# A change to a kernel

A Trainium2 kernel in Tile. Each change is traced through the code before it is run; then its result is given, and at the end why.

## The inputs

From the reference program:

~~~python
D_MODEL = 1024
BATCH = 1
SEQ = 512
DEPTH = 2
N_HEADS = 16
HEAD_DIM = D_MODEL // N_HEADS
N_KV_HEADS = 4
GROUP = N_HEADS // N_KV_HEADS
ROT_DIM = HEAD_DIM // 4
ROPE_THETA = 500000.0
WINDOW = 128
BLOCK = 128
CONV_WIDTH = D_MODEL
CONV_K = 3
D_FF = -(-8 * D_MODEL // (3 * 256)) * 256
Q_W = N_HEADS * HEAD_DIM
KV_W = N_KV_HEADS * HEAD_DIM
IN_COLS = Q_W + 2 * KV_W + 3 * CONV_WIDTH + 2 * D_MODEL
RMS_EPS = 1e-6
NEG_INF = -1e30
DEPTH_2 = 1
HEAD_DIM_2 = 64
N_MIXERS = 4
N_HEADS_TOTAL = D_MODEL // HEAD_DIM_2
HPM = N_HEADS_TOTAL // N_MIXERS
GW = HPM * HEAD_DIM_2
MIX_WIDTH = GW * N_MIXERS
DIFF_QK_DIM = HEAD_DIM_2 // 2
D_FF_2 = 2816
CONV_WIDTH_2 = 3
NUM_BUCKETS = 32
MAX_EXACT = NUM_BUCKETS // 2
MAX_DISTANCE = 128
N_BIAS_HEADS = 2 * HPM
Q_BLOCK = 128
CMP_LEN = 32
CMP_STRIDE = 16
SEL_LEN = 64
N_SEL = 16
WINDOW_2 = 512
FORCED_SCORE = 1.0e4
NEG = -1.0e30
EPS = 1e-6
P_IN = sum(SPLIT_SIZES)
_drawn_inputs = setup_inputs
def setup_inputs(seed=0):
    out = dict(first_inputs(seed))
    for name, value in second_inputs(seed + 1).items():
        if name != "x":
            out[name + "_2"] = value
    return out
def setup_inputs(seed=0):
    import zlib
    import numpy as np
    out = dict(_drawn_inputs(seed))
    spreads = {}
    factors = {'attn_sink': 8.0,
     'rel_bias_2': 4.963,
     'ada_b_2': 5.37,
     'norm_mix_g_2': 8.0,
     'norm_ffn_g_2': 8.0,
     'diff_qnorm_g_2': 8.0,
     'diff_knorm_g_2': 8.0,
     'diff_lambda_2': 29.287,
     'diff_subln_g_2': 51.162,
     'fox_qnorm_g_2': 8.0,
     'fox_knorm_g_2': 8.0,
     'fox_b_f_2': 47.147,
     'nsa_qnorm_g_2': 8.0,
     'nsa_knorm_g_2': 8.0,
     'nsa_pe_2': 3.017,
     'ffn_conv_b_2': 24.115}
    for name, (base, spread) in spreads.items():
        noise = np.random.default_rng([zlib.crc32(name.encode()), seed]).standard_normal(out[name].shape)
        drawn = base * np.exp(spread * noise) if base else spread * noise
        out[name] = __import__('jax').numpy.asarray(drawn.astype(out[name].dtype))
    for name, factor in factors.items():
        out[name] = (out[name] * factor).astype(out[name].dtype)
    return out
~~~

## The kernel

This version passes the check below. Parts that the changes do not touch are left out, as marked.

~~~python
import math
from contextlib import ExitStack
import numpy as np
import concourse.bass as bass
import concourse.tile as tile
from concourse import mybir
F32 = mybir.dt.float32
F32R = mybir.dt.float32r
AF = mybir.ActivationFunctionType
OP = mybir.AluOpType
P = 128
T = 512
D = 1024
NB = 8
# ... lines 15 to 17 left out
HD = 64
FF = 2816
NF = FF // P
# ... lines 21 to 24 left out
U = 1024
HV = ((0, 256), (256, 512))
def col_layout():
    off, lay = 0, {}
    def add(name, n):
        nonlocal off
        lay[name] = (off, n)
# ... lines 32 to 59 left out
def down_units(w):
    t = w.reshape(NF, P, NB, P).transpose(2, 0, 1, 3).reshape(NF, 8, P, P)
    return t.transpose(0, 2, 1, 3).reshape(NF, P, U)
def pack(inp):
# ... lines 64 to 82 left out
    aq, ak, av, bq, bk, bv, bf, cq, ck, cv, dq, dkc, dvc, dks, dvs, dkw, dvw, dg = (
# ... lines 84 to 101 left out
    lay, nc_ = col_layout()
    cols = np.zeros((P, nc_), np.float32)
# ... lines 104 to 117 left out
    rows = lambda v, n: np.tile(np.asarray(v).reshape(-1), n)[:, None]
# ... lines 119 to 141 left out
    sel = np.zeros((P, 4, 352), np.float32)
# ... lines 143 to 157 left out
    ct, st = np.ones((HD, T), np.float32), np.zeros((HD, T), np.float32)
    ct[0:8], ct[8:16] = c, c
    st[0:8], st[8:16] = -s, s
    rope = np.stack([np.tile(ct, (2, 1)), np.tile(st, (2, 1))], axis=1).reshape(P, 2 * T)
    return {
        "w": np.concatenate(units, axis=0),
        "cols": cols,
# ... lines 165 to 168 left out
        "sel": sel.reshape(P, 4 * 352),
# ... lines 170 to 172 left out
        "ada": np.asarray(inp["ada_w_2"])[0].reshape(NB, P, 6, U).transpose(2, 0, 1, 3).reshape(48, P, U),
        "x": np.ascontiguousarray(np.asarray(inp["x"])[0].T.reshape(NB, P, T).transpose(1, 0, 2).reshape(P, NB * T)),
    }
class FM:
    def __init__(self, k, name, n, dt):
        self.k, self.name, self.n, self.dt = k, name, n, dt
        self.t = {}
    def __getitem__(self, i):
        j = i // 2
        if j not in self.t:
            self.t[j] = self.k.blk(f"{self.name}{j}", [P, 2, T], self.dt)
        return self.t[j][:, i % 2, :]
class Pair:
    def __init__(self, k, name, n):
# ... lines 187 to 206 stand in the diff
    def __init__(self, k, w):
        self.k, self.w = k, w
        self.nu = w.shape[0]
        self.raw = {}
        self.hl = {}
        self.loaded = 0
        self.cut = 0
        self.used = 0
    def load_to(self, n):
        while self.loaded < min(n, self.nu):
            u = self.loaded
            t = self.k.rawp.tile([P, U], F32, name=f"raw{u}", tag="raw")
# ... lines 219 to 221 left out
    def cut_to(self, n):
        nc = self.k.nc
        while self.cut < min(n, self.nu):
            u = self.cut
            self.load_to(u + 1)
            raw = self.raw.pop(u)
            hi = self.k.blk(f"wh{u}", [P, U], F32R)
            lo = self.k.blk(f"wl{u}", [P, U], F32R)
            nc.scalar.copy(hi, raw)
            nc.vector.tensor_sub(lo, raw, hi.bitcast(F32))
            self.hl[u] = (hi, lo)
            self.cut += 1
            self.load_to(u + 1 + self.RAW)
    def next(self, ahead=2):
        self.cut_to(self.used + 1 + ahead)
        r = self.hl.pop(self.used)
        self.used += 1
        return r
class Kern:
    def __init__(self, ctx, tc, a, out):
        self.tc, self.nc, self.a, self.out = tc, tc.nc, a, out
        self.cpool = ctx.enter_context(tc.tile_pool(name="cpool", bufs=1))
        self.blkp = ctx.enter_context(tc.tile_pool(name="blkp", bufs=self.NBLK))
        self.rawp = ctx.enter_context(tc.tile_pool(name="rawp", bufs=self.NRAW))
        self.tmpp = ctx.enter_context(tc.tile_pool(name="tmpp", bufs=self.NTMP))
        self.dramp = ctx.enter_context(tc.tile_pool(name="dramp", bufs=1, space=bass.MemoryType.DRAM))
        self.xhp = ctx.enter_context(tc.tile_pool(name="xhp", bufs=self.NXH))
        self.smp = ctx.enter_context(tc.tile_pool(name="smp", bufs=3))
        self.psp = ctx.enter_context(tc.tile_pool(name="psp", bufs=8, space=bass.MemoryType.PSUM))
        self.uid = 0
        self.cur_set, self.set_ins, self.set_users = None, None, []
        self.lay, self.ncol = col_layout()
        self.st = Stream(self, a["w"])
# ... lines 255 to 257 left out
    def blk(self, name, shape, dt):
        return self.blkp.tile(shape, dt, name=self.n(name), tag="blk")
    def tmp(self, name="tmp", dt=F32):
        return self.tmpp.tile([P, T], dt, name=self.n(name), tag="tmp")
    def half(self, name):
        return self.smp.tile([P, 256], F32, name=self.n(name), tag=name, bufs=self.HALF[name])
    HALF = {"tsq": 3, "Rp": 2}
    NBLK, NTMP, NXH, NRAW = 39, 5, 5, 3
    def small(self, name, shape, dt=F32, bufs=3):
        return self.smp.tile(shape, dt, name=self.n(name), tag=name, bufs=bufs)
    TAIL = 4
    NHF = 4
    NH3 = 4
# ... lines 271 to 280 stand in the diff
    CA = (3, 4)
    CYC = ("att", "att", "mm")
    cyc = 0
    def col(self, name, i):
        o, _ = self.lay[name]
        return self.cols[:, o + i:o + i + 1]
    def setup(self):
        nc = self.nc
        self.cols = self.cpool.tile([P, self.ncol], F32, name="cols")
        nc.sync.dma_start(self.cols[:, :NB], self.a["cols"][:, :NB])
        xin = self.a["x"].rearrange("p (j a t) -> p j a t", j=4, a=2)
        self.xsrc = [[xin[:, j, :, t0:t1] for j in range(4)] for t0, t1 in HV]
        self.xpre = {}
        self.st.load_to(1)
        for j in range(4):
            self.xpre[0, j] = self.xload(0, j)
        self.st.load_to(3)
        self.cst = self.cpool.tile([P, 520], F32, name="cst")
        nc.sync.dma_start(self.cst, self.a["consts"])
        nc.sync.dma_start(self.cols[:, NB:], self.a["cols"][:, NB:])
# ... lines 301 to 304 left out
        self.ones = self.cpool.tile([P, P], F32, name="ones")
        nc.vector.memset(self.ones, 1.0)
        self.mhalf = self.cpool.tile([P, 4], F32, name="mhalf")
        nc.vector.memset(self.mhalf, -0.5)
        self.R = self.cpool.tile([P, T], F32, name="R")
# ... lines 310 to 332 left out
        self.act(e, e, AF.Exp, scale=-1.0)
# ... lines 334 to 345 left out
        self.act(r, s, AF.Exp, scale=-0.5)
# ... lines 347 to 350 left out
    def rstd(self, acc, hv, acc_tail=None):
        parts = [acc[:, a, hv[0]:hv[1]] for a in range(2)] if len(acc.shape) == 3 else [acc[:, hv[0]:hv[1]]]
        parts += acc_tail if acc_tail else []
        pc = self.ps("pc")
# ... lines 355 to 357 left out
    def colsum(self, pc, a, first, last):
        for i in range(2):
            self.nc.tensor.matmul(pc[:, i:i + 1], a[:, i * P:(i + 1) * P], self.ones[:, 0:1], start=first and i == 0,
                                  stop=last and i == 1)
    def colroot(self, pc):
        v = self.small("rs_v", [P, 4])[:, :2]
        r = self.small("rs_r", [P, 4])[:, :2]
        self.nc.vector.tensor_scalar(v, pc[:, :2], 1.0 / D, EPS, op0=OP.mult, op1=OP.add)
        self.rstd_small(v, r, 2)
        return r
    def bcast(self, r, n=4):
# ... lines 369 to 373 left out
        pb = self.ps("pb")
        nc.tensor.matmul(pb[:, :n * P], self.ones, dg[:, :n * P], start=True, stop=True)
        return pb
    def add_sq(self, acc, src, first, eng):
# ... lines 378 to 380 left out
        else:
            sq = self.tmp("sq")
            if len(acc.shape) == 3:
                sq = sq.rearrange("p (a t) -> p a t", a=2)
# ... lines 385 to 388 left out
        nc.scalar.activation(hi, src, AF.Copy, scale=g)
        nc.vector.scalar_tensor_tensor(lo, src, g, hi.bitcast(F32), op0=OP.mult, op1=OP.subtract)
    def xload(self, hi, j):
        if (hi, j) in self.xpre:
            return self.xpre.pop((hi, j))
        t = self.xhp.tile([P, 2, 256], F32, name=self.n("xh"), tag="xh")
        self.nc.sync.dma_start(t, self.xsrc[hi][j])
        return t
    def xstore(self, t, hi, j):
        d = self.dramp.tile([P, 2, 256], F32, name=self.n("xd"))
        self.nc.sync.dma_start(d, t)
        self.xdst[hi][j] = d
    def cross(self, tail, chain, head, fin, early=0):
# ... lines 402 to 417 left out
    def chain1(self, i, pend, h, gname, acc2):
        nc = self.nc
        t0, t1 = HV[i]
        sl = slice(t0, t1)
        if pend:
            acc, mg, sqs = pend
            pb = self.bcast(self.rstd(acc, HV[i], sqs[i]), 2)
            Rp = self.half("Rp")
            nc.scalar.copy(Rp, pb[:, :256])
        def post():
            for j in range(4):
                xt = self.xload(i, j)
                if pend:
                    self.residual(xt, mg.t[j][:, :, sl], Rp, xt)
                for a in range(2):
                    kb = 2 * j + a
                    self.scaled_split(h.hi[kb][:, sl], h.lo[kb][:, sl], xt[:, a, :], self.col(gname, kb))
                self.add_sq(acc2[:, :, sl], xt, j == 0, nc.vector)
                if pend:
                    self.xstore(xt, i, j)
        return post
    def residual(self, out, m, Rp, x):
        nc = self.nc
        nc.vector.tensor_mul(m, m, Rp[:, None, :].to_broadcast([P, 2, 256]))
        nc.vector.tensor_add(out, x, m)
    def fin1(self, i, acc2, rs):
        t0, t1 = HV[i]
# ... lines 445 to 449 left out
    def mm_kb(self, ps, w, h, kb, first, last, wk=None, hv=(0, T)):
        nc = self.nc
        wk = kb if wk is None else wk
        sl = slice(wk * P, (wk + 1) * P)
        t = slice(*hv)
        nc.tensor.matmul(ps[:, t], w[0][:, sl], h.hi[kb][:, t], start=first, stop=False)
        nc.tensor.matmul(ps[:, t], w[0][:, sl], h.lo[kb][:, t], start=False, stop=False)
        nc.tensor.matmul(ps[:, t], w[1][:, sl], h.hi[kb][:, t], start=False, stop=last)
    def mblock(self, h):
        w = self.st.next()
        ps = self.ps()
        for kb in range(NB):
            self.mm_kb(ps, w, h, kb, kb == 0, kb == NB - 1)
        return ps
    def layers(self):
        tail = pend = None
        for l in range(DEPTH):
            tail, pend = self.layer(l, tail, pend)
        return tail, pend
    def layer(self, l, tail, pend):
# ... lines 470 to 473 left out
        head = Head(self, h, 3, seq=l == 0)
# ... lines 475 to 481 left out
        for kb in range(NB):
# ... lines 483 to 498 left out
        def rope(ps):
            t1, t2 = self.tmp("t1"), self.tmp("t2")
# ... lines 501 to 556 left out
        self.attend = True
        self.band_attention(l, Q, KH, KL, V, o, bg)
        self.attend = False
# ... lines 560 to 582 left out
        mg = FM(self, "mg", NB, F32)
        acc = self.tmp("acc")
        m0 = NB - self.TAIL
        for m in range(m0):
            self.post_evac(self.mblock(tp), acc, m, mg, self.col(f"g_post_mix{l}", m), 0, T)
        ws, pss, sqs = [], [], ([], [])
        def tail(i):
            t0, t1 = HV[i]
            for m in range(m0, NB):
                if i == 0:
                    ws.append(self.st.next(ahead=1))
                    pss.append(self.ps())
                ps = pss[m - m0]
                for kb in range(NB):
                    self.mm_kb(ps, ws[m - m0], tp, kb, kb == 0, kb == NB - 1, hv=HV[i])
                self.post_evac(ps, acc, m, mg, self.col(f"g_post_mix{l}", m), t0, t1, sqs[i])
        return self.ffn1(l, tail, (acc, mg, sqs))
    def tail_sq(self, src, acc, sqs, last):
        t = self.half("tsq")
        self.nc.scalar.activation(t, src, AF.Square)
        if last:
            sqs.append(t)
        else:
            self.nc.gpsimd.tensor_add(acc, acc, t)
    def post_evac(self, ps, acc, m, mg, g, t0, t1, sqs=None):
        nc = self.nc
        if sqs is None:
            self.add_sq(acc[:, t0:t1], ps[:, t0:t1], m == 0, nc.gpsimd)
        else:
            self.tail_sq(ps[:, t0:t1], acc[:, t0:t1], sqs, m == NB - 1)
        nc.scalar.activation(mg[m][:, t0:t1], ps[:, t0:t1], AF.Copy, scale=g)
    def ffn1(self, l, tail, pend):
        nc = self.nc
        h = Pair(self, "hf", NB)
        acc2 = self.blk("acc2", [P, 2, T], F32)
        head = Head(self, h, self.NHF)
        rs = {}
        self.cross(tail, lambda i: self.chain1(i, pend, h, f"g_pre_ffn{l}", acc2), head,
                   lambda i: self.fin1(i, acc2, rs), early=self.NHF)
        hid = Pair(self, "hid", NF)
        for i in range(NF):
            pg = head.ps.pop(0) if head.ps else self.mblock(h)
            g = self.tmp("gs")
            nc.vector.tensor_mul(g, pg, self.R)
            self.act(g, g, AF.Silu)
            nc.gpsimd.tensor_mul(g, g, self.R)
            pu = head.ps.pop(0) if head.ps else self.mblock(h)
# ... lines 630 to 660 stand in the diff
            t = m * NF + kb
            if t % 8 == 0 or t == 0:
                self.dw = self.st.next()
            w[t // 8] = self.dw
        return w
    def down_mm(self, ps, w, hid, m, hv):
# ... lines 667 to 681 stand in the diff
        PP, DEN, PT = {}, {}, {}
        sink0 = self.lay[f"sink{l}"][0]
        LO = [0, 0, P, 2 * P]
# ... lines 685 to 690 left out
        def S(h):
            g = h // 4
            PP[h] = (self.blk("pp", [P, U], F32), self.xtile("pp3"))
            m = self.small("at_m", [P, 4], bufs=6)
            sk = self.cols[:, sink0 + h:sink0 + h + 1]
            for i in range(4):
# ... lines 697 to 702 left out
                nc.vector.tensor_tensor_reduce(out=pslice(h, i), in0=ps[:, :n], in1=self.band[:, b0:b0 + n],
                                               scale=0.125, scalar=sk, op0=OP.add, op1=OP.max,
                                               accum_out=m[:, i:i + 1])
            nm = self.small("at_nm", [P, 4], bufs=6)
            nc.vector.tensor_scalar(nm, m, -1.0, None, op0=OP.mult)
            den = self.small("at_den", [P, 4], bufs=6)
            es = self.small("at_es", [P, 4], bufs=6)
            for i in range(4):
                self.act(pslice(h, i), pslice(h, i), AF.Exp, bias=nm[:, i:i + 1],
                                     accum_out=den[:, i:i + 1])
            self.act(es, nm, AF.Exp, bias=sk)
# ... lines 714 to 716 left out
            for i in range(4):
                nc.gpsimd.tensor_scalar(pslice(h, i), pslice(h, i), r[:, i:i + 1], 0.0, op0=OP.mult, op1=OP.add)
# ... lines 719 to 738 left out
        def O(h):
# ... lines 740 to 742 left out
            seq = [(0, 0, 256, 0), (3, 256, T, 0), (1, 0, 384, 1), (2, P, T, 2)]
# ... lines 744 to 768 left out
    def bias_tables(self):
        nc = self.nc
        oh = self.blk("oh", [33, 768], F32)
# ... lines 772 to 774 left out
        ohr = self.blk("ohr", [33, 768], F32R)
# ... lines 776 to 778 left out
        row = self.blk("row", [8, 640], F32)
        for c0, c1, c2 in ((0, 512, 512), (512, 768, 640)):
            ps = self.ps("tb")
            for i, t in enumerate(tabr):
                nc.tensor.matmul(ps[0:8, :c1 - c0], t, ohr[:, c0:c1], start=i == 0, stop=i == 1)
            nc.scalar.copy(row[:, c0:c2], ps[0:8, :c2 - c0])
        self.row_d = self.dramp.tile([8, 640], F32, name="row_d")
        nc.sync.dma_start(self.row_d, row)
        self.bias_d = self.dramp.tile([8, P, 640], F32, name="bias_d")
    def bias_copy(self, h):
        self.nc.sync.dma_start(self.bias_d[h], self.row_d[h:h + 1].to_broadcast([P, 640]))
    def load_bias(self, h0):
        F = FM(self, "F", 4, F32)
# ... lines 792 to 795 left out
    def ada_start(self):
        nc = self.nc
        self.ca = self.cpool.tile([P, NB], F32, name="ca")
        o, _ = self.lay["c"]
        c = self.cols[:, o:o + NB]
        self.sigmoid_small(self.ca, c, [P, NB])
# ... lines 802 to 810 stand in the diff
        if i >= 48:
            return
# ... lines 813 to 819 stand in the diff
            nc.vector.tensor_scalar(self.ada_acc, t, self.ca[:, 0:1], None, op0=OP.mult)
# ... lines 821 to 851 stand in the diff
                                           ("ngq", "ngk", 2, 0.125))):
            nc.vector.scalar_tensor_tensor(self.gk[:, i:i + 1], self.col(q, 0), sc, self.col(k, j), op0=OP.mult,
                                           op1=OP.mult)
        self.subg = sm("subg8", 1)
        nc.vector.tensor_scalar(self.subg, self.col("subg", 0), 1.0 - (0.8 - 0.6 * math.exp(-0.0)), None,
                                op0=OP.mult)
        lm = self.tmp("lm")[:, 0:64]
        o = self.lay["lam"][0]
        lv = self.cols[:, o:o + P].rearrange("p (a b d) -> p a b d", a=2, b=2)
        nc.vector.tensor_mul(lm.rearrange("p (a d) -> p a d", a=2), lv[:, :, 0, :], lv[:, :, 1, :])
        ls = self.small("ls", [P, 2], bufs=1)
        nc.vector.reduce_sum(ls, lm.rearrange("p (a d) -> p a d", a=2), axis=mybir.AxisListType.X)
        self.act(ls, ls, AF.Exp)
        self.nlam = sm("nlam", 1)
# ... lines 866 to 878 stand in the diff
        self.pastr = self.cpool.tile([P, 2 * P], F32R, name="pastr")
        nc.vector.tensor_copy(self.pastr, c2[:, P:384])
        self.identr = self.cpool.tile([P, P], F32R, name="identr")
        nc.vector.tensor_copy(self.identr, self.ident)
        t = self.tmp("sbraw")
# ... lines 884 to 925 stand in the diff
                                    self.ident[:, None, :].to_broadcast([P, 2, P]),
                                    r[:, :, None].to_broadcast([P, 2, P]), op=OP.mult)
            def go():
                pb = self.ps(name)
                nc.tensor.matmul(pb[:, :256], self.ones, dg, start=True, stop=True)
                return pb[:, :256]
            return go
        def keep(pb):
# ... lines 934 to 996 stand in the diff
        box = {}
        def go(tb0):
            nc = self.nc
            if not box:
                box["w"] = [self.st.next(ahead=0) for _ in range(nun)]
            self.st.cut_to(self.st.used + (tb0 + tbs) // 2)
            ws = box["w"]
            ps = self.ps("tm")
            for kb in range(NB):
                w = ws[kb // per]
                sl = slice((kb % per) * cols, (kb % per + 1) * cols)
                for i in range(tbs):
                    o = ps[:, i * cols:(i + 1) * cols]
                    tsl = slice((tb0 + i) * P, (tb0 + i + 1) * P)
                    nc.tensor.matmul(o, h.hi[kb][:, tsl], w[0][:, sl], start=kb == 0 and i == 0, stop=False)
                    nc.tensor.matmul(o, h.hi[kb][:, tsl], w[1][:, sl], start=False, stop=False)
                    nc.tensor.matmul(o, h.lo[kb][:, tsl], w[0][:, sl], start=False,
                                     stop=kb == NB - 1 and i == tbs - 1)
            evac(tb0, ps[:, :tbs * cols])
        return [lambda t=t: go(t) for t in range(0, 4, tbs)]
    def tm_split(self, h, cols, per, evac):
        nun = -(-NB // per)
        box = {}
        def kbs(tb0, k0, k1):
            nc = self.nc
            if "w" not in box:
                box["w"] = [self.st.next(ahead=0) for _ in range(nun)]
            if k0 == 0:
                box["ps"] = self.ps("tm")
            ps = box["ps"]
            for kb in range(k0, k1):
                w = box["w"][kb // per]
                sl = slice((kb % per) * cols, (kb % per + 1) * cols)
                for i in range(2):
                    o = ps[:, i * cols:(i + 1) * cols]
                    tsl = slice((tb0 + i) * P, (tb0 + i + 1) * P)
                    nc.tensor.matmul(o, h.hi[kb][:, tsl], w[0][:, sl], start=kb == 0 and i == 0, stop=False)
                    nc.tensor.matmul(o, h.hi[kb][:, tsl], w[1][:, sl], start=False, stop=False)
                    nc.tensor.matmul(o, h.lo[kb][:, tsl], w[0][:, sl], start=False, stop=kb == NB - 1 and i == 1)
# ... lines 1036 to 1041 left out
    def v_pair(self, V, n):
        def evac(tb0, ps):
            V[tb0]
            vv = V.t[tb0 // 2][:, :, :n * P].rearrange("p t (g a d) -> p t g a d", g=n, a=2)
            s = ps.rearrange("p (t g d) -> p t g d", t=2, g=n)
            for i in range(2):
                self.v_evac(vv[:, i, :, 0, :], vv[:, i, :, 1, :], s[:, i])
        return evac
    def norm4(self, xs, ng, gsz, outs=None):
# ... lines 1051 to 1054 left out
        for t, x in enumerate(xs):
            sq = self.tmp("tmsq")[:, :n]
# ... lines 1057 to 1061 left out
        rb = r.rearrange("p (t a) -> p t a", t=4)[:, :, :, None].to_broadcast([P, 4, ng, gsz])
# ... lines 1063 to 1068 left out
        ps = self.ps("tofm")
# ... lines 1070 to 1072 left out
    def q_stack(self, ps, dst0, dst1, scale=None):
        nc = self.nc
        lo, hi = slice(0, 64), slice(64, 128)
# ... lines 1076 to 1083 left out
    def k_dup(self, ps, KH, KL, g, n=T):
        nc = self.nc
        nc.scalar.activation(KH, ps, AF.Copy, scale=g)
        nc.vector.scalar_tensor_tensor(KL, ps, g, KH.bitcast(F32), op0=OP.mult, op1=OP.subtract)
# ... lines 1088 to 1124 left out
    def sm_scores(self, passes, bias):
        nc = self.nc
        a, b = self.blk("pp", [P, U], F32), self.xtile("pp3")
        sl = [(b if i == 2 else a)[:, self.PO[i]:self.PO[i] + (i + 1) * P] for i in range(4)]
# ... lines 1129 to 1140 left out
        for i in range(4):
            self.act(sl[i], sl[i], AF.Exp, bias=nm[:, i:i + 1], accum_out=den[:, i:i + 1])
# ... lines 1143 to 1145 left out
    def sm_scale(self, sl, r):
        for i in range(4):
            self.nc.gpsimd.tensor_scalar(sl[i], sl[i], r[:, i:i + 1], 0.0, op0=OP.mult, op1=OP.add)
    def sm_trans(self, sl):
# ... lines 1150 to 1157 left out
        for b in range(3):
            t = self.blk("ptb", [P, 2, T], F32R)
            c0 = P if b else 0
            if b == 2:
                nc.gpsimd.memset(t[:, :, 0:P].bitcast(F32), 0.0)
            self.split(t[:, 0, c0:], t[:, 1, c0:], banks[b][:, c0:])
            out.append(t)
        return out
    def pv(self, ps, V, t, first, last):
        seq = [(0, 0, T, 0, 0), (1, P, T, 1, P), (2, 2 * P, T, 2, 2 * P), (3, 2 * P, T, 2, 0)]
        for a in range(2):
            for j, c0, c1, b, s0 in seq:
                self.nc.tensor.matmul(ps[:, c0:c1], V(j), t[b][:, a, s0:s0 + c1 - c0],
                                      start=first and a == 0 and j == 0, stop=last and a == 1 and j == 3)
    def o_out(self, ps, dst, half):
        nc = self.nc
        own = slice(0, 64) if half == 0 else slice(64, 128)
        ot = self.tmp("ot")
        nc.scalar.copy(ot[own], ps[64:128])
        nc.vector.tensor_add(dst[own], ps[0:64], ot[own])
    def block2(self, tail, pend):
# ... lines 1179 to 1185 stand in the diff
        self.b2_masks()
        o = FM(self, "o2", NB, F32)
        lo_h, hi_h = slice(0, 64), slice(64, 128)
        Qc, KHc, KLc = FM(self, "Qc", 4, F32R), FM(self, "KHc", 4, F32R), FM(self, "KLc", 4, F32R)
        for m in range(2):
            self.q_stack(head.ps[m], Qc[2 * m], Qc[2 * m + 1], scale=0.125)
        for m in range(2):
            ps = head.ps[2 + m]
# ... lines 1194 to 1201 left out
        xa = [self.blk("xa", [P, 4, 256], F32) for _ in range(2)]
        Va = FM(self, "Va", 4, F32R)
        vsw = self.blk("vsw", [P, 4, 256], F32R)
        xd = self.blk("xd", [P, 4, 256], F32)
        fg = self.small("fg", [P, 4, 16], bufs=1)
        kcvc = self.blk("kcvc", [P, T], F32)
        ksw = self.blk("ksw", [P, 4, 2, P], F32)
        Q4, K4 = FM(self, "Q4", 8, F32R), FM(self, "K4", 8, F32R)
        xbq = self.blk("xbq", [P, 4, 256], F32)
        xbk = [self.blk("xbk", [P, 2, T], F32) for _ in range(2)]
# ... lines 1212 to 1216 left out
        F = {}
        box = {}
        def sw_evac(tb, ps):
            vv = vsw[:, tb, :].rearrange("p (g a d) -> p g a d", g=2, a=2)
            self.v_evac(vv[:, :, 0, :], vv[:, :, 1, :], ps[:, 0:128].rearrange("p (g d) -> p g d", g=2))
            nc.scalar.copy(fg[:, tb, :], ps[:, 128:144])
# ... lines 1223 to 1226 left out
        def norm_group(xs, ng, gsz, outs=None):
            def evac(tb, ps):
                nc.scalar.copy(xs[tb // 2], ps.rearrange("p (t a b) -> p t a b", t=2, a=ng))
            return self.tm_group(h, 256, 4, evac, 2) + [lambda: self.norm4(xs, ng, gsz, outs)]
# ... lines 1231 to 1239 stand in the diff
                t = self.blk("selraw", [P, 704], F32)
                nc.sync.dma_start(t, self.a["sel"][:, a * 704:(a + 1) * 704])
                for b in range(2):
                    nc.scalar.copy(box["zs"][:, (2 * a + b) * 160:(2 * a + b + 1) * 160], t[:, b * 352:b * 352 + 160])
                    nc.vector.tensor_copy(box["ys"][:, (2 * a + b) * 192:(2 * a + b + 1) * 192],
                                          t[:, b * 352 + 160:(b + 1) * 352])
        def diff_fm(fb):
            ps = self.to_fm(lambda tb: xa[fb // 2][:, tb, :], (fb % 2) * P)
            hl = self.blk("dhl", [P, 2, T], F32R)
# ... lines 1249 to 1253 left out
        def diff_sel(fb, part):
            zs, ys = box["zs"], box["ys"]
            hl = box["dhl", fb]
            for a in (2 * part, 2 * part + 1):
                p2 = self.ps("sel")
# ... lines 1259 to 1279 left out
        def fox_pre():
            box["x"] = self.fox_cum(fg)
            box["cmask"] = self.blk("cmask", [P, 2, T], F32)[:, 0, :]
            nc.gpsimd.memset(box["cmask"][:, 0:384], 0.0)
            nc.gpsimd.tensor_copy(box["cmask"][:, 384:T], self.caus)
        def fox_pre2():
            x, rows = box.pop("x")
            box["cum"] = self.fox_rows(x), rows
        def nsa_gates():
            box["gates"] = self.small("gates", [P, 4, 16], bufs=1)
            self.sigmoid_small(box["gates"], fg, [P, 4, 16])
# ... lines 1291 to 1295 left out
        def osplit(m):
            self.split(op_.hi[m], op_.lo[m], o[m])
        P1 = lambda f, *a: (lambda: f(*a))
        aq, ak = (norm_group(halves(x, 8), 8, 32) for x in xa)
        av = self.tm_group(h, 256, 4, self.v_pair(Va, 4), 2)
        g272 = self.tm_group(h, 272, 3, sw_evac, 1)
        bq = norm_group(halves(xbq, 4), 4, HD)
        kd = [x.rearrange("p t (a c b) -> p t a c b", a=4, c=2) for x in xbk]
        bk = norm_group([x[:, :, :, 1, :] for x in kd], 4, HD, [[x[:, :, :, 0, :] for x in kd]])
        bv = self.tm_group(h, 256, 4, self.v_pair(Vb, 4), 2)
        nd = norm_group(halves(xd, 4), 4, HD)
# ... lines 1307 to 1313 stand in the diff
        bg_fox = [nsa_kcvc, P1(fox_q, 1), P1(fox_k, 2), cmps[0], nd[0], cmps[1], P1(fox_k, 3), nd[1], cmps[2], nd[2],
                  cmps[3], nsa_gates, nsa_bias, P1(nsa_k, 0), cmps[4], P1(nsa_q, 0), cmps[5], P1(nsa_k, 1), cmps[6],
                  P1(nsa_q, 1)]
        bg_nsa = [P1(osplit, m) for m in range(6)]
# ... lines 1318 to 1320 left out
        self.attend = True
# ... lines 1322 to 1325 left out
        self.attend = False
        for m in range(6, NB):
            osplit(m)
        acc = self.tmp("acc")
        xn = FM(self, "xn", NB, F32)
        for i in range(2):
            for j in range(4):
                xn[2 * j]
                nc.sync.dma_start(xn.t[j][:, :, HV[i][0]:HV[i][1]], self.xsrc[i][j])
        def evac(ps, m, t0, t1, sqs=None):
            xm = xn[m][:, t0:t1]
            nc.vector.scalar_tensor_tensor(xm, ps[:, t0:t1], self.mod[:, 16 + m:17 + m], xm, op0=OP.mult, op1=OP.add)
            if sqs is None:
                self.add_sq(acc[:, t0:t1], xm, m == 0, nc.gpsimd)
            else:
                self.tail_sq(xm, acc[:, t0:t1], sqs, m == NB - 1)
        m0 = NB - self.TAIL
        for m in range(m0):
            evac(self.mblock(op_), m, 0, T)
        ws, pss, sqs = [], [], ([], [])
        def tail(i):
            for m in range(m0, NB):
                if i == 0:
                    ws.append(self.st.next(ahead=1))
                    pss.append(self.ps())
                ps = pss[m - m0]
                for kb in range(NB):
                    self.mm_kb(ps, ws[m - m0], op_, kb, kb == 0, kb == NB - 1, hv=HV[i])
                evac(ps, m, *HV[i], sqs[i])
        h = Pair(self, "h3", NB)
        head = Head(self, h, self.NH3)
# ... lines 1357 to 1361 left out
    def ffn2(self, h, head, xd):
        nc = self.nc
        hid = Pair(self, "hid2", NF)
# ... lines 1365 to 1391 left out
    def sb_head(self, hd, Q, KH, KL, V, o):
        nc = self.nc
        box = {}
# ... lines 1395 to 1423 left out
        def C():
# ... lines 1425 to 1431 left out
            for a in range(2):
                for j, (b, c0, c1, q0) in enumerate(grp):
                    for j2 in range(j, 4):
# ... lines 1435 to 1437 left out
                        last = a == 1 and j2 == 3 and j != 2
# ... lines 1439 to 1453 left out
    def diff_head(self, hd, Q4, K4, V, F, o):
        nc = self.nc
        box = {}
        def S():
            bias = lambda i: F["a"][hd][:, (3 - i) * P:T]
# ... lines 1459 to 1477 left out
    def diff_sub(self, t, dst):
        nc = self.nc
        ps = self.ps("dsub")
# ... lines 1481 to 1485 left out
        def post():
            p2 = self.ps("dsub2")
            for tb in range(4):
                nc.tensor.transpose(p2[:, tb * P:(tb + 1) * P], t[:, 1, tb * P:(tb + 1) * P], self.ident)
            nc.scalar.activation(dst, p2, AF.Copy, scale=self.subg)
        return post
    def fox_cum(self, fg):
# ... lines 1493 to 1498 left out
        self.act(e, e, AF.Exp, scale=-1.0)
# ... lines 1500 to 1509 left out
        ps = self.ps("cum")
# ... lines 1511 to 1520 left out
        hi = self.small("fx_hi", [P, 4, 4], F32R, bufs=1)
# ... lines 1522 to 1532 left out
        rows = self.small("fx_rows", [P, 4], bufs=1)
# ... lines 1534 to 1545 left out
    def fox_head(self, hd, Q, KH, KL, V, env, o):
        nc = self.nc
        box = {}
        def Pre():
            ab, rows = env["cum"]
# ... lines 1551 to 1617 left out
    def nsa_head(self, hd, Qd, KH, KL, env, vsw, F, o):
        nc = self.nc
        box = {}
# ... lines 1621 to 1644 left out
        def cmp_s():
# ... lines 1646 to 1652 left out
            pc = self.small("pc", [P, 4, 32], bufs=2)
# ... lines 1654 to 1671 left out
        def cmp_t():
            pc = box.pop("pc")
# ... lines 1674 to 1698 left out
~~~

## The check

Each version is built for the chip and then run in the instruction-level simulator with its race detector on. The run must end, and the outputs must be finite and agree with the reference within bounds. A version can fail by a data race, a semaphore race, a deadlock, NaN or inf, wrong values, a read of memory that it has not written, or a refusal by the build. The simulator fills memory that was never written with NaN and refuses most reads of bytes that still belong to an earlier tile. Tile gives a tile its slot at its first write; tiles of one tag take their slots in the order in which the code first writes them, while other ready work may be reordered; a deadlock over slots is found when the kernel is built.

## Change 1, to the kernel above

~~~diff
--- before.py
+++ after.py
@@ -187,20 +187,25 @@
         self.hi = FM(k, name + "h", n, F32R)
         self.lo = FM(k, name + "l", n, F32R)
 class Head:
-    def __init__(self, k, h, n, seq=False):
-        self.k, self.h, self.n, self.seq = k, h, n, seq
+    def __init__(self, k, h, n, seq=False, cuts=False):
+        self.k, self.h, self.n, self.seq, self.cuts = k, h, n, seq, cuts
         self.w, self.ps = [], []
     def run(self, i):
+        self.start(i)
+        self.go(i, 0, NB * self.n)
+    def start(self, i):
         k = self.k
         if i == 0:
             self.w = [k.st.next(ahead=0) for _ in range(self.n)]
             self.ps = [k.ps("hd") for _ in range(self.n)]
-        else:
+        elif not self.cuts:
             k.st.cut_to(k.st.used + 3)
+    def go(self, i, a, b):
+        k = self.k
         seq = [(kb, j) for kb in range(NB) for j in range(self.n)]
         if self.seq and i == 0:
             seq.sort(key=lambda t: t[1] // self.seq)
-        for kb, j in seq:
+        for kb, j in seq[a:b]:
             k.mm_kb(self.ps[j], self.w[j], self.h, kb, kb == 0, kb == NB - 1, hv=HV[i])
 class Stream:
     RAW = 3
@@ -271,10 +276,12 @@
     PS_CHAIN = ("s", "pt", "o", "z", "c")
     PS_SIDE = ("pc", "pb", "cum", "cmp", "cmpT", "cmpK", "ada", "sc", "ptc")
     PS_BUFS = {"att": 5, "mm": 2, "side": 1}
-    attend = False
+    attend = xing = False
     def ps(self, name="ps"):
         tag = "att" if name in self.PS_CHAIN else "side" if name in self.PS_SIDE else "mm"
-        if tag == "mm" and not self.attend:
+        if tag == "mm" and self.xing:
+            tag = "mm" if name in ("row", "tm") else "att"
+        elif tag == "mm" and not self.attend:
             tag = self.CYC[self.cyc % len(self.CYC)]
             self.cyc += 1
         return self.psp.tile([P, T], F32, name=self.n(name), tag=tag, bufs=self.PS_BUFS[tag])
@@ -630,31 +637,45 @@
             t = self.tmp("hidf")
             nc.vector.tensor_mul(t, pu, g)
             self.split(hid.hi[i], hid.lo[i], t)
-            if l == 0 and 2 <= i < 14:
+            if 2 <= i < 14:
                 self.ada_step()
                 self.ada_step()
         fg = FM(self, "fg", NB, F32)
         acc = self.tmp("acc")
         g = f"g_post_ffn{l}"
-        for m in range(NB - 1):
-            self.post_evac(self.down_block(hid, m, self.ada_step if l else None), acc, m, fg, self.col(g, m), 0, T)
-        box, sqs = [], ([], [])
-        def tail(i):
-            t0, t1 = HV[i]
-            if i == 0:
-                box.append(self.down_units(NB - 1))
-                box.append(self.ps())
-            self.down_mm(box[1], box[0], hid, NB - 1, HV[i])
-            self.post_evac(box[1], acc, NB - 1, fg, self.col(g, NB - 1), t0, t1, sqs[i])
+        m0 = NB - self.DTAIL[l]
+        ms = range(m0, NB)
+        for m in range(m0):
+            self.post_evac(self.down_block(hid, m), acc, m, fg, self.col(g, m), 0, T)
+        ws, pss, sqs = {}, [], ([], [])
+        last = (NB * NF - 1) // 8
+        def unit(u, kb):
+            if u not in ws:
+                ws[u] = self.dw if kb and not ws else self.st.next(ahead=int(u < last or len(ms) == 1))
+            return ws[u]
+        def mm(i, m, kb):
+            u, r = divmod(m * NF + kb, 8)
+            self.mm_kb(pss[m - m0], unit(u, r), hid, kb, kb == 0, kb == NF - 1, wk=r, hv=HV[i])
         def part(i, k0, k1):
             for kb in range(k0, k1):
-                t = (NB - 1) * NF + kb
-                self.mm_kb(box[1], box[0][t // 8], hid, kb, kb == 0, kb == NF - 1, wk=t % 8, hv=HV[i])
+                for m in ms:
+                    mm(i, m, kb)
         def evac(i):
-            t0, t1 = HV[i]
-            self.post_evac(box[1], acc, NB - 1, fg, self.col(g, NB - 1), t0, t1, sqs[i])
+            for m in ms:
+                self.post_evac(pss[m - m0], acc, m, fg, self.col(g, m), *HV[i], sqs[i])
+        def tail(i):
+            if i == 0:
+                for m in ms:
+                    pss.append(self.ps())
+                    for kb in range(NF):
+                        mm(0, m, kb)
+                    self.post_evac(pss[m - m0], acc, m, fg, self.col(g, m), *HV[0], sqs[0])
+            else:
+                part(1, 0, NF)
+                evac(1)
         tail.part, tail.evac = part, evac
         return tail, (acc, fg, sqs)
+    DTAIL = (1, 2)
     def down_units(self, m):
         w = {}
         for kb in range(NF):
@@ -667,15 +688,13 @@
         for kb in range(NF):
             t = m * NF + kb
             self.mm_kb(ps, w[t // 8], hid, kb, kb == 0, kb == NF - 1, wk=t % 8, hv=hv)
-    def down_block(self, hid, m, side=None):
+    def down_block(self, hid, m):
         ps = self.ps()
         for kb in range(NF):
             t = m * NF + kb
             if t % 8 == 0:
                 self.dw = self.st.next()
             self.mm_kb(ps, self.dw, hid, kb, kb == 0, kb == NF - 1, wk=t % 8)
-            if side and t % 6 == 5:
-                side()
         return ps
     def band_attention(self, l, Q, KH, KL, V, o, bg):
         nc = self.nc
@@ -802,9 +821,7 @@
         nc.vector.tensor_mul(self.ca, self.ca, c)
         self.mod = self.cpool.tile([P, 48], F32, name="mod")
         self.ada_i = 0
-        self.ada_raw = {}
-        self.ada_seen = 0
-        self.ada_open = []
+        self.ada_raw = None
     def ada_step(self):
         nc = self.nc
         i = self.ada_i
@@ -813,7 +830,7 @@
         self.ada_i += 1
         if i == 0:
             self.ada_load(0)
-        t = self.ada_raw.pop(i)
+        t = self.ada_raw
         g, kb = divmod(i, NB)
         if kb == 0:
             self.ada_acc = self.blk("adaacc", [P, U], F32)
@@ -821,31 +838,26 @@
         else:
             nc.vector.scalar_tensor_tensor(self.ada_acc, t, self.ca[:, kb:kb + 1], self.ada_acc, op0=OP.mult,
                                            op1=OP.add)
-        for n in range(i + 1, min(48, i + (2 if i < 24 else 3))):
-            if n not in self.ada_raw and n >= self.ada_seen:
-                self.ada_load(n)
+        if i + 1 < 48:
+            self.ada_load(i + 1)
         if kb == NB - 1:
-            self.ada_open.append((g, self.ada_acc))
-            if g < 3:
-                self.ada_close()
-    def ada_close(self, count=1):
-        nc = self.nc
-        for g, acc in self.ada_open[:count]:
-            ps = self.ps("adasum")
+            ps = self.ps("ada")
             for m in range(NB):
-                nc.tensor.matmul(ps[:, m:m + 1], acc[:, m * P:(m + 1) * P], self.ones[:, 0:1], start=True, stop=True)
+                nc.tensor.matmul(ps[:, m:m + 1], self.ada_acc[:, m * P:(m + 1) * P], self.ones[:, 0:1], start=True,
+                                 stop=True)
             o = self.lay["ada_b"][0] + g * NB
             nc.vector.tensor_add(self.mod[:, g * NB:(g + 1) * NB], ps[:, :NB], self.cols[:, o:o + NB])
-        self.ada_open = self.ada_open[count:]
     def ada_load(self, i):
-        self.ada_seen = i + 1
-        self.ada_raw[i] = self.blk("adaraw", [P, U], F32)
-        self.nc.sync.dma_start(self.ada_raw[i], self.a["ada"][i])
+        self.ada_raw = self.blk("adaraw", [P, U], F32)
+        self.nc.sync.dma_start(self.ada_raw, self.a["ada"][i])
     def b2_consts(self):
         nc = self.nc
         sm = lambda n, c: self.cpool.tile([P, c], F32, name=n)
         self.G1, self.G2 = sm("G1", NB), sm("G2", NB)
-        self.gain(self.G1, 8, "nmg")
+        for G, o, n in ((self.G1, 8, "nmg"), (self.G2, 32, "nfg")):
+            c0 = self.lay[n][0]
+            nc.vector.scalar_tensor_tensor(G, self.mod[:, o:o + NB], 1.0, self.cols[:, c0:c0 + NB], op0=OP.add,
+                                           op1=OP.mult)
         self.gk = sm("gk", 5)
         for i, (q, k, j, sc) in enumerate((("dgq", "dgk", 0, 32 ** -0.5), ("fgq", "fgk", 0, 0.125),
                                            ("ngq", "ngk", 0, 0.125), ("ngq", "ngk", 1, 0.125),
@@ -866,13 +878,8 @@
         nc.vector.scalar_tensor_tensor(self.nlam, ls[:, 0:1], 0.8 - 0.6 * math.exp(-0.0), ls[:, 1:2], op0=OP.add,
                                        op1=OP.subtract)
         nc.vector.tensor_scalar(self.nlam, self.nlam, -1.0, None, op0=OP.mult)
-    def gain(self, G, o, n):
-        c0 = self.lay[n][0]
-        self.nc.vector.scalar_tensor_tensor(G, self.mod[:, o:o + NB], 1.0, self.cols[:, c0:c0 + NB], op0=OP.add,
-                                            op1=OP.mult)
     def b2_masks(self):
         nc = self.nc
-        self.gain(self.G2, 32, "nfg")
         c2 = self.xtile("consts2")
         nc.sync.dma_start(c2[:, :384], self.a["consts2"])
         self.tri = c2[:, 0:P]
@@ -884,42 +891,62 @@
         nc.sync.dma_start(t[:, :2 * P], self.a["sb"])
         self.sbm = self.xtile("sbm", F32R)[:, :2 * P]
         nc.vector.tensor_copy(self.sbm, t[:, :2 * P])
-    def affine(self, xs, h, G, sh, R, sl, j):
+    def affine(self, xs, h, G, sh, R, sl, j, act=True):
         nc = self.nc
         t = self.tmp("hn").rearrange("p (a t) -> p a t", a=2)
-        u = self.tmp("hu").rearrange("p (a t) -> p a t", a=2)
+        u = self.tmp("hu").rearrange("p (a t) -> p a t", a=2) if act else t
         xs[2 * j], h.hi[2 * j], h.lo[2 * j]
         nc.vector.tensor_mul(t, xs.t[j][:, :, sl], R[:, None, :].to_broadcast([P, 2, 256]))
         for a in range(2):
             kb = 2 * j + a
-            aff = dict(scale=G[:, kb:kb + 1], bias=self.mod[:, sh + kb:sh + kb + 1])
-            nc.scalar.activation(h.hi[kb][:, sl], t[:, a], AF.Identity, **aff)
-            nc.scalar.activation(u[:, a], t[:, a], AF.Identity, **aff)
+            g, b = G[:, kb:kb + 1], self.mod[:, sh + kb:sh + kb + 1]
+            nc.scalar.activation(h.hi[kb][:, sl], t[:, a], AF.Identity, scale=g, bias=b)
+            if act:
+                nc.scalar.activation(u[:, a], t[:, a], AF.Identity, scale=g, bias=b)
+            else:
+                nc.vector.tensor_scalar(u[:, a], t[:, a], g, b, op0=OP.mult, op1=OP.add)
         return lambda: nc.vector.tensor_sub(h.lo.t[j][:, :, sl], u, h.hi.t[j][:, :, sl].bitcast(F32))
+    def affines(self, xs, h, G, sh, R, sl):
+        lo = []
+        for j in range(4):
+            lo.append(self.affine(xs, h, G, sh, R, sl, j))
+            if j:
+                lo[j - 1]()
+        lo[3]()
     def chain2(self, i, h, G, sh, xs, acc, sq):
         pb = self.bcast(self.rstd(acc, HV[i], sq), 2)
         R = self.half("Rp")
         self.nc.scalar.copy(R, pb[:, :256])
-        def post():
-            for j in range(4):
-                self.affine(xs, h, G, sh, R, slice(*HV[i]), j)()
-        return post
+        return lambda: self.affines(xs, h, G, sh, R, slice(*HV[i]))
     def cross2(self, tail, pend, h, head, G, sh, mid):
         nc = self.nc
         acc, mg, sqs = pend
         self.xdst = [[None] * 4 for _ in range(2)]
         E = mybir.EngineType
         st = self.st
-        def squares(i, j, pc):
-            sl = slice(*HV[i])
+        def square(i, j):
             sq = self.tmp("sq").rearrange("p (a t) -> p a t", a=2)
-            nc.scalar.activation(sq, mg.t[j][:, :, sl], AF.Square)
+            nc.scalar.activation(sq, mg.t[j][:, :, slice(*HV[i])], AF.Square)
+            return sq
+        def sums(pc, sq, j):
             for a in range(2):
                 self.colsum(pc, sq[:, a], j == 0 and a == 0, j == 3 and a == 1)
-        def resid(i, j, Rp):
-            m = mg.t[j][:, :, slice(*HV[i])]
-            self.residual(m, m, Rp, self.xload(i, j))
-            self.xstore(m, i, j)
+        def resids(i, pb):
+            sl = slice(*HV[i])
+            R = keep(pb)
+            x = [self.xload(i, j) for j in range(4)]
+            m = [mg.t[j][:, :, sl] for j in range(4)]
+            rb = lambda r: r[:, None, :].to_broadcast([P, 2, 256])
+            for j in (2, 3):
+                nc.gpsimd.tensor_mul(m[j], m[j], rb(R))
+            out = []
+            for j in range(4):
+                if j < 2:
+                    nc.vector.tensor_mul(m[j], m[j], rb(pb))
+                nc.vector.tensor_add(m[j], x[j], m[j])
+                out.append(square(i, j))
+                self.xstore(m[j], i, j)
+            return out
         def rows(r, name):
             dg = self.tmp("dg")[:, :256]
             nc.vector.tensor_tensor(dg.rearrange("p (a b) -> p a b", a=2),
@@ -934,63 +961,56 @@
             R = self.half("Rp")
             nc.scalar.copy(R, pb)
             return R
+        def sumroot(i, fill, name):
+            pc = self.ps("pc")
+            self.colsum(pc, acc[:, slice(*HV[i])], True, False)
+            fill()
+            self.colsum(pc, sqs[i][0], False, True)
+            return rows(self.colroot(pc), name)
+        self.xing = True
         with self.tc.manual_schedule(engines={E.PE, E.DVE}):
             tail(0)
+            go = sumroot(0, lambda: tail.part(1, 0, 2), "row")
+            tail.part(1, 2, 5)
+            sq = resids(0, go())
             pc = self.ps("pc")
-            self.colsum(pc, acc[:, 0:256], True, False)
-            tail.part(1, 0, 3)
-            self.colsum(pc, sqs[0][0], False, True)
-            go = rows(self.colroot(pc), "rowa")
-            tail.part(1, 3, 10)
-            Rp = go()
-            for j in range(4):
-                resid(0, j, Rp)
+            tail.part(1, 5, 10)
+            sums(pc, sq[0], 0)
+            sums(pc, sq[1], 1)
+            tail.part(1, 10, 13)
             st.cut_to(st.used + 1)
-            tail.part(1, 10, NF)
+            sums(pc, sq[2], 2)
+            sums(pc, sq[3], 3)
+            go = rows(self.colroot(pc), "row")
+            tail.part(1, 13, 17)
+            st.cut_to(st.used + 2)
+            R = keep(go())
+            tail.part(1, 17, NF)
             tail.evac(1)
+            self.affines(mg, h, G, sh, R, slice(*HV[0]))
+            st.cut_to(st.used + 3)
+            head.start(0)
+            head.go(0, 0, 10)
+            go = sumroot(1, lambda: head.go(0, 10, 12), "row")
+            st.cut_to(st.used + 1)
+            head.go(0, 12, 18)
+            sq = resids(1, go())
+            st.cut_to(st.used + 2)
+            head.go(0, 18, 32)
             pc = self.ps("pc")
-            squares(0, 0, pc)
-            squares(0, 1, pc)
-            pcx = self.ps("pcx")
-            self.colsum(pcx, acc[:, 256:512], True, False)
-            self.colsum(pcx, sqs[1][0], False, True)
-            squares(0, 2, pc)
-            squares(0, 3, pc)
-            go = rows(self.colroot(pc), "rowb")
-            gox = rows(self.colroot(pcx), "rowc")
-            self.ada_close(1)
-            R = keep(go())
-            st.cut_to(st.used + 2)
-            self.ada_close(2)
-            Rx = keep(gox())
-            lo = [self.affine(mg, h, G, sh, R, slice(*HV[0]), j) for j in range(2)]
-            lo[0]()
-            lo.append(self.affine(mg, h, G, sh, R, slice(*HV[0]), 2))
-            lo[1]()
-            lo.append(self.affine(mg, h, G, sh, R, slice(*HV[0]), 3))
-            lo[2]()
-            lo[3]()
-            st.cut_to(st.used + 4)
-            for j in range(4):
-                resid(1, j, Rx)
-            head.run(0)
-            pc = self.ps("pc")
-            squares(1, 0, pc)
-            squares(1, 1, pc)
+            sums(pc, sq[0], 0)
+            sums(pc, sq[1], 1)
             mid[0]()
-            squares(1, 2, pc)
-            squares(1, 3, pc)
-            go = rows(self.colroot(pc), "rowd")
+            sums(pc, sq[2], 2)
+            sums(pc, sq[3], 3)
+            go = rows(self.colroot(pc), "row")
             mid[1]()
             R = keep(go())
-            lo = [self.affine(mg, h, G, sh, R, slice(*HV[1]), j) for j in range(2)]
-            lo[0]()
-            lo.append(self.affine(mg, h, G, sh, R, slice(*HV[1]), 2))
-            lo[1]()
-            lo.append(self.affine(mg, h, G, sh, R, slice(*HV[1]), 3))
-            lo[2]()
-            lo[3]()
-            head.run(1)
+            self.affines(mg, h, G, sh, R, slice(*HV[1]))
+            st.cut_to(st.used + 1)
+            head.start(1)
+            head.go(1, 0, 32)
+        self.xing = False
         self.xsrc = self.xdst
     def tm_group(self, h, cols, per, evac, tbs):
         nun = -(-NB // per)
@@ -1179,7 +1199,7 @@
         nc = self.nc
         self.b2_consts()
         h = Pair(self, "h2", NB)
-        head = Head(self, h, 4, seq=2)
+        head = Head(self, h, 4, seq=2, cuts=True)
         Vc = FM(self, "Vc", 4, F32R)
         vc = self.tm_split(h, 256, 4, self.v_pair(Vc, 4))
         self.cross2(tail, pend, h, head, self.G1, 0, vc)
@@ -1231,9 +1251,8 @@
         def halves(x, ng):
             v = x.rearrange("p t (a b) -> p t a b", a=ng)
             return [v[:, 0:2], v[:, 2:4]]
-        def diff_bias():
+        def diff_prep():
             F["a"] = self.load_bias(0)
-        def diff_prep():
             box["zs"] = self.blk("zs", [P, 4 * 160], F32R)
             box["ys"] = self.blk("ys", [P, 4 * 192], F32R)
             for a in range(2):
@@ -1307,7 +1326,7 @@
         dfm = [P1(diff_fm, f) for f in range(4)]
         sel = [[P1(diff_sel, f, p) for p in range(2)] for f in range(4)]
         bg_sb = [aq[0], aq[1], ak[0], aq[2], ak[1], diff_prep, dfm[0], ak[2], sel[0][0], av[0], dfm[2], sel[0][1],
-                 sel[2][0], av[1], diff_bias, sel[2][1]]
+                 sel[2][0], av[1], sel[2][1]]
         bg_diff = [g272[0], dfm[1], g272[1], sel[1][0], g272[2], dfm[3], g272[3], sel[1][1], sel[3][0], bq[0], ksw_norm,
                    sel[3][1], bq[1], fox_pre, bk[0], bq[2], bk[1], fox_pre2, bv[0], bk[2], P1(fox_q, 0), bv[1],
                    P1(fox_k, 0), P1(fox_k, 1)]
~~~

### Trace

1. Hunks in order.
- `Head`: `run` splits into `start` and `go(i, a, b)`; `cuts` skips `cut_to`.
- `ps`: under `xing`, "row" and "tm" take tag mm (2 banks), other default names take att (5).
- `ffn1`: `ada_step` runs at 2 <= i < 14 in both layers; the tail covers `DTAIL[l]` blocks; new `unit`, `mm`, `ws`, `pss`.
- `down_block`: loses `side`.
- `ada_*`: a single `ada_raw`; the sum closes at once in `ps("ada")`, tag side.
- `b2_consts`: G1 and G2 both read `mod`; `gain` removed.
- `affine`, `affines`, `chain2`: the `lo` subtraction lags one step; tmp tags.
- `cross2`: reordered; `resids`, `sumroot`, `square`; tags tmp (5), xh (5), Rp (2), side (1), mm, att, blk.
- `block2`: `cuts=True`; `load_bias(0)` moves into `diff_prep`.

2. Is `mod` complete before G2 reads it? 12 values of i times 2 steps times 2 layers give 48. Group 5 closes at i = 13 of layer 1, before `b2_consts`, which reads columns 8:16 and 32:40. `ada_raw` is loaded for i + 1 after step i reads `t`. One adaraw and one adaacc stay live from layer 0 on, as `ada_load` of unit 24 did earlier. The eight `start=True` matmuls write separate columns and nothing accumulates; the Trainium skill, "PSUM — Partial Sum Buffer", says a first matmul clears bits and leaves data. `mod` is fully written.

3. Are the down units right? Layer 0: m0 = 7, t = 154, u = 19, r = 2; `kb and not ws` holds, so `self.dw`, unit 19 fetched at t = 152, is reused. Unit 20 uses `ahead=int(True)`, unit 21 `len(ms) == 1`, giving 1. Layer 1: m0 = 6, t = 132, u = 16, r = 4; `self.dw` was fetched at t = 128, unit 16. Units 17 to 21 follow at r = 0; `last` = 175 // 8 = 21, so unit 21 has ahead 0 and cuts nothing further. Block 7 starts at t = 154 with unit 19 already in `ws`. Indices agree.

4. Sum of squares with two tail blocks: `tail_sq` for m = 6 adds into `acc` on GpSimd from the SBUF tile `tsq`; m = 7 is appended to `sqs`. `sumroot(0)` follows `tail(0)`, `sumroot(1)` follows `tail.evac(1)`. Accumulation of half 1 starts with `kb == 0` in each block's own bank. tsq has 3 slots and at most 2 are live. The sum is whole.

5. PSUM tags. att: `pss` takes 2, since `xing` is set before `tail(0)`; they are released by `tail.evac(1)` before `head.start(0)` takes 4 of 5. mm: the first row is now read by `keep(pb)` and by `tensor_mul(m[j], m[j], rb(pb))` for j < 2; the second and third are read by `keep`/`resids`; `mid[0]` takes "tm" and holds it; the fourth row takes the other slot, whose last reader has run. side: each `pc` is closed by `colroot` before the next `self.ps("pc")` is written. ACT and DVE both read `pb`; Tile serialises two engines on one bank. GpSimd reads `R`, which is in SBUF. No tag is overdrawn.

6. Rp and xh. Rp, 2 slots: R from `resids(0)` (readers: two GpSimd muls), R for `affines` half 0, R from `resids(1)`, R for half 1; each third write finds the first finished. xh: four loads in 5 slots, each released by its `tensor_add`; the half-1 loads wait on half-0 adds that come earlier. Values: `m*R + x` per j, identical to `residual`. These hold.

7. tmp, 5 slots, is the place under pressure. `acc = self.tmp("acc")` is now read last in `sumroot(1)`, after `self.affines(... HV[0])` and `head.go(0, 0, 10)`, so it holds one slot throughout and 4 remain.
- `resids(0)`: dg is released by `go()`; four `sq` plus acc make 5. The next dg needs a slot; `sums(pc, sq[0], 0)` precedes `colroot` and frees one. Fits.
- All sq are freed by the sums before the second dg.

8. `affines` for half 0 with acc live. DVE is under `manual_schedule(engines={E.PE, E.DVE})`; program order: mul t0, mul t1, lo0, mul t2, lo1, mul t3, lo2, lo3. Tmp first writes in code order: t0, u0, t1, u1, t2, u2, t3, u3. t is released by its four ACT reads, u by its `lo`.
- t0, u0, t1, u1 take the 4 slots. u1 needs none freed.
- lo0 needs u0 and hi, both written; it frees u0. t0 is already free after ACT.
- t2 takes t0's slot, u2 takes u0's or t1's; lo1 frees u1; t3 and u3 follow.
No write waits on a later DVE instruction. The lag of one fits in 4 slots, provided `acc2`-style holders are absent from tmp: `acc2` is a blk tile. For half 1 acc is gone. In `chain2`, `acc` of block2 is read by `rstd` per half and may be live in half 0, which gives the same count of 4; `cross` is left out, so other holders there cannot be counted.

9. `resids(1)`: acc is released by the first colsum of `sumroot(1)`; dg by `go()`. Four sq hold until after `head.go(0, 18, 32)`. One slot stays free; `mid[0]` runs after sq0 and sq1 are freed. The body of `tm_split`'s returned steps is left out. No cycle shows.

10. blk, 39 slots, during `cross2` half 0. Live after `tail(0)`: hid 11 + 11 = 22, fg 4, units 16 to 21 = 12: 38. `st.cut_to(st.used + 1)` after `tail.part(1, 10, 13)` needs 2 slots, with 1 free, so 40 unless something is released. By kb < 13, hid pairs j = 0..5 have had their last read for both m, since `part` runs `for kb ... for m in ms`: at `part(1, 0, 10)` already 5 pairs times 2 = 10 tiles are free, and unit 16 (kb 0..3) too. The cut fits. Does `tail(0)` itself fit? The peak is 38, with adaraw and adaacc released at step 47. The order of writes: fg3 is first written at the evac of m = 6, unit 21 is cut on fetching unit 20; total 38 of 39. Earlier, at m = 5, units 13 to 18 are cut with ahead 2, at most 4 live (8) plus 22 plus 3 = 33. Any further live blk tile would have to come from left-out lines; `self.xsrc` tiles are in DRAM. With one spare slot, one more holder is tolerated.

11. Head and stream. `cut_to(used + 3)` then `head.start(0)` takes 4 with `ahead=0`; hid is gone by then. `seq` has 32 entries; the slices 0:10, 10:12, 12:18, 18:32 cover it once, in order. `mid[0]` fetches 2 units, cut ahead by `used + 2`. `head.go(1, 0, 32)` follows `affines` of half 1, which writes `h`. Order of units is unchanged.

12. `load_bias(0)` moves from place 15 to place 6 of `bg_sb`, holding 2 blk tiles longer during attention. `bias_d` writers are called from left-out lines; the blk total there cannot be formed. In layer 1's FFN loop, ada adds up to 3 blk tiles, the load that layer 0 already carries with the same loop.

13. Weighing. No printed line gives a wrong value, an illegal operand or an unwritten read. The riskiest new holding is blk at the end of `tail(0)`, 38 of 39, closed by `ahead=int(u < last or len(ms) == 1)` giving 0 for unit 21; next come tmp in `affines` at 5 of 5 and the earlier `load_bias(0)`. If a fault exists it would be a slot deadlock at build. The forecast is a pass.

Verdict before the run: it passes the check (chance of passing: 62 in 100).

### Result

The version passed the check.

## Why change 1 passed

A near version deadlocked:

~~~text
DeadlockException: Deadlock detected!
Tile pc_2817_17701 (needed by I-17702, InstMemset from kernel.py::1669) is waiting for a slot of tag 'pc' of pool 'smp' (bufs=2); all of that tag's slots are held by pc_2733_17367, pc_2775_17531.
Tile raw293_14533 (needed by I-14534, InstDMACopy from kernel.py::224) is waiting for a slot of tag 'raw' of pool 'rawp' (bufs=3); all of that tag's slots are held by raw290_14255, raw291_14312, raw292_14372.
Tile rowd_2210_14493 (needed by I-14494, InstMatmult from kernel.py::955) is waiting for a slot of tag 'mm' of pool 'psp' (bufs=2); all of that tag's slots are held by hd_2178_14257, hd_2181_14260.
[cut]
~~~

From that version to this one:

~~~diff
--- before.py
+++ after.py
@@ -277,8 +277,10 @@
     PS_SIDE = ("pc", "pb", "cum", "cmp", "cmpT", "cmpK", "ada", "sc", "ptc")
     PS_BUFS = {"att": 5, "mm": 2, "side": 1}
-    attend = False
+    attend = xing = False
     def ps(self, name="ps"):
         tag = "att" if name in self.PS_CHAIN else "side" if name in self.PS_SIDE else "mm"
-        if tag == "mm" and not self.attend:
+        if tag == "mm" and self.xing:
+            tag = "mm" if name in ("row", "tm") else "att"
+        elif tag == "mm" and not self.attend:
             tag = self.CYC[self.cyc % len(self.CYC)]
             self.cyc += 1
@@ -966,7 +968,8 @@
             self.colsum(pc, sqs[i][0], False, True)
             return rows(self.colroot(pc), name)
+        self.xing = True
         with self.tc.manual_schedule(engines={E.PE, E.DVE}):
             tail(0)
-            go = sumroot(0, lambda: tail.part(1, 0, 2), "rowa")
+            go = sumroot(0, lambda: tail.part(1, 0, 2), "row")
             tail.part(1, 2, 5)
             sq = resids(0, go())
@@ -979,5 +982,5 @@
             sums(pc, sq[2], 2)
             sums(pc, sq[3], 3)
-            go = rows(self.colroot(pc), "rowb")
+            go = rows(self.colroot(pc), "row")
             tail.part(1, 13, 17)
             st.cut_to(st.used + 2)
@@ -989,5 +992,5 @@
             head.start(0)
             head.go(0, 0, 10)
-            go = sumroot(1, lambda: head.go(0, 10, 12), "rowc")
+            go = sumroot(1, lambda: head.go(0, 10, 12), "row")
             st.cut_to(st.used + 1)
             head.go(0, 12, 18)
@@ -1001,5 +1004,5 @@
             sums(pc, sq[2], 2)
             sums(pc, sq[3], 3)
-            go = rows(self.colroot(pc), "rowd")
+            go = rows(self.colroot(pc), "row")
             mid[1]()
             R = keep(go())
@@ -1008,4 +1011,5 @@
             head.start(1)
             head.go(1, 0, 32)
+        self.xing = False
         self.xsrc = self.xdst
     def tm_group(self, h, cols, per, evac, tbs):
~~~

The weakest place is the PSUM tag of the broadcast rows in `cross2`. The four `hd` accumulators open in half 0 and stay live through `head.go(1, 0, 32)` until `block2` reads `head.ps`. That second half needs `h` from `self.affines`, which needs `R = keep(go())`, which needs a bank for the last row. The rule comes from the code and the message: a tile cannot wait on a tag whose slots are all held by tiles released only after it.

The line that keeps it is `tag = "mm" if name in ("row", "tm") else "att"`, active under `self.xing = True`. All four `hd` tiles go to att (4 of 5), and mm's 2 slots serve only "tm" and the rows.

In the near version the tags came from `CYC = ("att", "att", "mm")`. With period 3, the first and fourth of four `hd` tiles can both land on mm. The message shows `hd_2178_14257` and `hd_2181_14260` holding both slots while `rowd_2210_14493` waits, which closes the cycle. The waits on 'raw' and 'pc' are likely downstream of it.

The kernel before the change also drew these tags from `CYC`, but between its four `hd` tiles and `rowd` stood only the "tm" of `mid[0]`. If `mid[0]` draws one tile, `rowd` came five draws after the first `hd`, so it took att whenever the first and fourth `hd` took mm. The near version draws `rowc` in between as well; six draws give `rowd` the tag of the first and fourth `hd`, as the message shows. A chip run: not run.

The trace in hindsight. Step 5 decided it: it placed `hd` on att at 4 of 5 and gave the fourth row the mm slot beside "tm". Step 13 ranked blk, tmp and `load_bias(0)` as riskiest and left this place out.

Step 2 is false in "One adaraw and one adaacc stay live from layer 0 on": step 23 has `kb == NB - 1` and closes group 2, so only adaraw 24 crosses between the layers.

Step 5 assumed one "tm" from the left-out `mid` steps; steps 8, 9, 10 and 12 rested on left-out holders. The pass settles that blk (38 counted of 39), tmp at 5 of 5 and the earlier `load_bias(0)` all build.

To carry over. When a change reorders PSUM allocations whose tag comes from a rotating counter such as `CYC`, work out the tag of each accumulator that stays open across both halves. Check that they do not fill every slot of a tag that a tile on their own dependency path still needs.
